# A change to a kernel

A Trainium2 kernel in raw Bass. Each change is traced through the code before it is run; then its result is given, and at the end why.

## The inputs

From the reference program:

~~~python
D_MODEL = 2048
BATCH = 1
SEQ = 256
DEPTH = 1
N_MIXERS = 4
N_META = 16
D_FF = 5632
DEEPNORM_ALPHA = (2 * DEPTH) ** 0.25
DEEPNORM_BETA = (8 * DEPTH) ** -0.25
LN_EPS = 1e-5
RWKV_HEAD_DIM = 64
RWKV_HEADS = D_MODEL // RWKV_HEAD_DIM
RWKV_DECAY_LORA = max(32, int(round(1.8 * D_MODEL ** 0.5 / 32)) * 32)
RWKV_AAA_LORA = max(32, int(round(1.8 * D_MODEL ** 0.5 / 32)) * 32)
RWKV_GATE_LORA = max(32, int(round(0.6 * D_MODEL ** 0.8 / 32)) * 32)
RWKV_GN_EPS = 64e-5
RG_BLOCKS = 16
D_RNN = ((4 * D_MODEL // 3) // (RG_BLOCKS * 8)) * RG_BLOCKS * 8
RG_BLOCK_DIM = D_RNN // RG_BLOCKS
RG_C = 8.0
CONV_W = 4
FOX_HEAD_DIM = 128
FOX_HEADS = D_MODEL // FOX_HEAD_DIM
FOX_BLOCK = 128
ML_HEADS = 8
ML_QK = D_MODEL // 2
ML_V = D_MODEL
ML_DQK = ML_QK // ML_HEADS
ML_DV = ML_V // ML_HEADS
ML_CHUNK = 64
ML_EPS = 1e-6
kernel_name = 'hybrid_interleaved_rwkv7_rglru_fox_mlstm'
~~~

The reference program's inputs, by name, type and shape:

~~~text
x: float32 [1, 256, 2048]
meta_tokens: float32 [16, 2048]
ln_g: float32 [1, 3, 2048]
ln_b: float32 [1, 3, 2048]
ffn_in: float32 [1, 2, 2048, 11264]
ffn_out: float32 [1, 2, 5632, 2048]
rwkv_mix: float32 [6, 2048]
rwkv_w_rkv: float32 [3, 2048, 2048]
rwkv_w0: float32 [2048]
rwkv_w1: float32 [2048, 96]
rwkv_w2: float32 [96, 2048]
rwkv_a0: float32 [2048]
rwkv_a1: float32 [2048, 96]
rwkv_a2: float32 [96, 2048]
rwkv_g1: float32 [2048, 256]
rwkv_g2: float32 [256, 2048]
rwkv_k_k: float32 [2048]
rwkv_k_a: float32 [2048]
rwkv_r_k: float32 [32, 64]
rwkv_gn_g: float32 [2048]
rwkv_gn_b: float32 [2048]
rwkv_w_o: float32 [2048, 2048]
rg_w_in: float32 [2048, 5376]
rg_conv_w: float32 [4, 2688]
rg_conv_b: float32 [2688]
rg_w_a: float32 [16, 168, 168]
rg_b_a: float32 [2688]
rg_w_x: float32 [16, 168, 168]
rg_b_x: float32 [2688]
rg_lambda: float32 [2688]
rg_w_o: float32 [2688, 2048]
fox_w_in: float32 [2048, 6160]
fox_b_f: float32 [16]
fox_w_o: float32 [2048, 2048]
ml_w_in: float32 [2048, 6160]
ml_b_if: float32 [2, 8]
ml_norm_g: float32 [2048]
ml_w_o: float32 [2048, 2048]
~~~

## The kernel

This version passes the check below. Parts that the changes do not touch are left out, as marked.

~~~python
from contextlib import ExitStack
from math import exp
import numpy as np
import concourse.bass as bass
from concourse import mybir
F32 = mybir.dt.float32
F32R = mybir.dt.float32r
ALU = mybir.AluOpType
ACT = mybir.ActivationFunctionType
P = 128
D = 2048
D_FF = 5632
SEQ = 256
N_META = 16
L = SEQ + N_META
# ... lines 16 to 18 left out
CHUNK = 64
PAD = CHUNK - N_META
NCH = (L + PAD) // CHUNK
LP = NCH * CHUNK
# ... lines 23 to 36 left out
def constants():
    p = np.arange(P)
    head, s = p // CHUNK, p % CHUNK
    t = np.arange(CHUNK)
    same = (head[:, None] == np.arange(2)[None, :]).astype(np.float32)[:, :, None]
    c = {
# ... lines 43 to 46 left out
        "bd": same * np.ones((1, 1, CHUNK)),
        "bd_strict": same * (s[:, None] < t[None, :])[:, None, :],
        "incl": s[:, None] <= t[None, :],
        "bd_i": same * (s[:, None] == t[None, :])[:, None, :],
        "restart": np.broadcast_to(np.arange(LP) % CHUNK != 0, (P, LP)),
    }
    for b in [1] + LEVELS:
        up = (s[:, None] // (2 * b) == t[None, :] // (2 * b)) & (s[:, None] // b < t[None, :] // b)
        if b == 1:
            c["offT1"] = same * up[:, None, :]
# ... lines 57 to 59 left out
class Group:
    def __init__(self, weight, column, step, width=WIDE):
        self.weight, self.column, self.step, self.width = weight, column, step, width
class Phase:
    def __init__(self, name, steps, nb, groups, rhs, tok, ready, side=None):
        self.name, self.steps, self.nb, self.groups = name, steps, nb, groups
        self.rhs, self.tok, self.ready, self.side = rhs, tok, ready, side
        self.n = tok.stop - tok.start
        self.kind = name.rstrip("01")
def number(phases):
    block, uses = 0, [0] * RING
    count = {"staged": 0, "pairs": 0, "added": 0, "projected": 0}
    for ph in phases:
# ... lines 73 to 89 left out
        ph.end = block
# ... lines 91 to 93 left out
def rwkv_layer(nc, x, meta, w, vec, const, out):
    with ExitStack() as ctx:
# ... lines 96 to 140 left out
        def tmp(name, *shape):
            t = at(name, [P, *shape], cursor[0])
            cursor[0] += -(-int(np.prod(shape)) * 4 // 32) * 32
            assert cursor[0] <= 4 * XBYTES, (name, cursor[0])
            return t
        def tmp2(name, *shape):
            t = nc.alloc_sbuf_tensor_at(name, [P, *shape], F32, offset=rings0 + cursor[0])
            cursor[0] += -(-int(np.prod(shape)) * 4 // 32) * 32
            assert cursor[0] <= 3 * RING * KB * WIDE * 4, (name, cursor[0])
            return t
        CC, BD = (NCH, CHUNK), (NCH, 2, CHUNK)
        LANES = (0, 1)
        def lanes(alloc, name, *shape):
            return [alloc(f"{name}{q}", *shape) for q in LANES]
        def both(alloc, name, *shape):
# ... lines 156 to 167 stand in the diff
        ZZ, TI = lanes(tmp2, "ZZ", *BD), lanes(tmp2, "TI", *BD)
# ... lines 169 to 178 stand in the diff
        RN = LWD
        RGB = at("RGB", [P, 2, SEQ], 7 * XBYTES + 24 * L)
        RG = [RGB[:, q] for q in LANES]
        YC = [XT[:, q, 0:SEQ] for q in LANES]
        YQ = [SQK[q][:].rearrange("p c t -> p (c t)")[:, CHUNK:] for q in LANES]
# ... lines 184 to 187 left out
        hi_made, lo_made, blocks_multiplied = sem("hi_made"), sem("lo_made"), sem("blocks_multiplied")
# ... lines 189 to 203 left out
        ALL, REAL = slice(0, L), slice(N_META, L)
# ... lines 205 to 215 left out
        def square(name, weight, rhs, tok, ready, side=None):
            return Phase(name, KD // 4, KD // KB, [Group(weight, 0, 2 * WIDE), Group(weight, WIDE, 2 * WIDE)],
                         rhs, tok, ready, side)
# ... lines 219 to 222 left out
        proj_k = square("k", wkv[1], mixed(1, ALL), ALL, mix_ready(0), side=1)
        proj_v = square("v", wkv[2], mixed(0, ALL), ALL, mix_ready(1), side=2)
        proj_r = square("r", wkv[0], mixed(1, REAL), REAL, mix_ready(2))
        w_o = square("w_o", w["rwkv_w_o"], lambda h, k: YA[:, h, k, :], REAL, lambda j: (y_lo_made, KB * (j + 1)))
        in1, out1 = ffn(1, REAL)
        phases = [in0, out0, proj_k, proj_v, proj_r, w_o, in1, out1]
# ... lines 229 to 237 left out
        def load_blocks(sp, ph, between=None):
            def body(t, first):
                for g, grp in enumerate(ph.groups):
                    for j in range(ph.nb):
                        if first and g == 0 and j == AHEAD and between:
                            between()
                        slot = j % RING
                        wait(sp, lo_made, block_of(ph, t, g, j) - 2)
                        rows = grp.weight[j * KB * P:(j + 1) * KB * P, :].rearrange("(k p) n -> p k n", p=P)
                        sp.dma_start(RAW[:, slot, :, 0:grp.width],
                                     rows[:, :, bass.ds(grp.column + t * grp.step, grp.width)])\
                          .then_inc(raw_landed[slot], 16)
            loop(sp, ph, body)
        def split_hi(act, ph, t, g, j):
# ... lines 252 to 254 left out
            wait(act, blocks_multiplied, block_of(ph, t, g, j) - 2)
            nc.scalar.activation(WH[:, slot, :, 0:width], RAW[:, slot, :, 0:width], ACT.Copy).then_inc(hi_made, 1)
        def split_lo(dve, ph, t, g, j):
            slot, width = j % RING, ph.groups[g].width
            dve.wait_ge(hi_made, block_of(ph, t, g, j) + 1)
            wait(dve, blocks_multiplied, block_of(ph, t, g, j) - 2)
# ... lines 261 to 275 left out
        def multiply(pe, ph, before_block=None):
            def body(t, first):
                for g, grp in enumerate(ph.groups):
                    wait_for_banks(pe, ph, t, g)
                    for j in range(ph.nb):
# ... lines 281 to 296 left out
                        mm.then_inc(blocks_multiplied, 1)
# ... lines 298 to 308 left out
        def epilogue_act(act, ph, t, g):
# ... lines 310 to 315 left out
            act.wait_ge(blocks_multiplied, block_of(ph, t, g, ph.nb))
# ... lines 317 to 326 left out
        def epilogue_dve(dve, ph, t, g):
            if ph.kind == "in" and g == 1:
                dve.wait_ge(blocks_multiplied, block_of(ph, t, g, ph.nb))
                dve.wait_ge(stage_filled, ph.staged0 + t + 1)
                wait(dve, h_lo_made, ph.pairs0 + t)
                nc.vector.tensor_tensor(HV[:, :, 0:ph.n], STAGE[:, :, 0:ph.n],
                                        PS[:, 2:4, 0:ph.n], ALU.mult).then_inc(hv_made, 1)
            elif ph.kind in ("out", "w_o"):
                dve.wait_ge(stage_filled, ph.staged0 + 2 * t + g + 1)
                xt = X[:, bass.ds(4 * t + 2 * g, 2), ph.tok]
                nc.vector.scalar_tensor_tensor(out=xt, in0=xt, scalar=ALPHA, in1=STAGE[:, :, 0:ph.n],
                                               op0=ALU.mult, op1=ALU.add).then_inc(residual_added, 1)
# ... lines 339 to 343 left out
        AHEAD = 3
        def with_epilogues(eng, ph, split, epilogue, late=None, side=None, ahead=0, after=None, close=True):
            last = len(ph.groups) - 1
            def body(t, first):
                for g in range(last + 1):
                    for j in range(ph.nb):
                        k = 4 * t + 2 * g + j // 2
                        mixes = side and ph.side is not None and j % 2
                        if mixes and eng is nc.vector:
                            mix_dve(eng, ph.side, k, j // 2)
                        if not (first and g == 0 and j < ahead):
                            split(eng, ph, t, g, j)
                        before = not first or g > 0
                        if j == 1 and before:
                            epilogue(eng, ph, t if g else t - 1, g - 1 if g else last)
                        if j == 2 and before and late and g == 0:
                            late(eng, ph, t - 1)
                        if after and not before:
                            if j == 1:
                                epilogue(eng, after, after.steps - 1, len(after.groups) - 1)
                            if j == 2 and after.kind == "in" and eng is nc.vector:
                                split_hidden(eng, after, after.steps - 1)
                        if mixes:
                            side(eng, ph.side, k, j // 2)
            loop(eng, ph, body)
            if close:
                epilogue(eng, ph, ph.steps - 1, last)
        def mix_tile(dve, to, vector, k):
            return nc.vector.scalar_tensor_tensor(out=to, in0=XX[:, k, :], scalar=PAR[:, V_MIX + vector, bass.ds(k, 1)],
                                                  in1=X[:, k, :], op0=ALU.mult, op1=ALU.add)
        def mix_dve(dve, v, k, half):
            if v == 1:
                dve.wait_ge(lora_summed, KD + 1)
            if v == 2:
                dve.wait_ge(blocks_multiplied, proj_k.end)
# ... lines 379 to 385 left out
        def mix_act(act, v, k, half):
# ... lines 387 to 455 left out
        def ln_dve(dve, n, tok, between=None):
# ... lines 457 to 465 left out
            nc.vector.tensor_scalar(RS[:, 0:N], PS[:, 5, 0:N], LN_EPS, None, ALU.add).then_inc(ln_eps_added, 1)
# ... lines 467 to 469 left out
        def scale_dve(dve, n, k, tok):
            nc.vector.scalar_tensor_tensor(out=X[:, k, tok], in0=X[:, k, tok], scalar=PAR[:, V_LN_G + n, k:k + 1],
                                           in1=RS[:, 0:tok.stop - tok.start], op0=ALU.mult, op1=ALU.mult)\
# ... lines 473 to 496 left out
        def y_lo_dve(dve, k):
            dve.wait_ge(y_hi_made, k + 1)
            nc.vector.tensor_tensor(YA[:, 1, k], KVR[:, 2, k, REAL], YA[:, 0, k].bitcast(F32), ALU.subtract)\
              .then_inc(y_lo_made, 1)
        names = """pair_done lora_landed vectors_picked zw_made za_made zg_made gate_copied w_tanh a_tanh
# ... lines 502 to 508 stand in the diff
        S = {n: sem(n) for n in names}
        NI = KD // 2
        NL = len(LEVELS)
        NY = NCH - 1
        TURNS = [list(range(c, min(c + 4, 3 * NCH))) for c in range(0, 3 * NCH, 4)]
# ... lines 514 to 522 left out
        def spread(ap):
            return ap.rearrange("p c (o t) -> p c o t", o=1).to_broadcast((P, ap.shape[1], 2, CHUNK))
        def masked(name, n=NCH):
            return C[name][:].rearrange("p (o h t) -> p o h t", o=1, h=2).to_broadcast((P, n, 2, CHUNK))
        def incl():
            return C["incl"][:].rearrange("p (o t) -> p o t", o=1).to_broadcast((P, NY, CHUNK))
        def bank(q, b, n):
            return PS[:, 4 * q + b, 0:n]
        def product(q, n, c0=0):
            at_ = 2048 * q + 2 * LP * n
            return FLAT[:, at_ + P * c0:at_ + 2 * LP].rearrange("p (c h t) -> p c h t", h=2, t=CHUNK)
        def each_chunk(q, n, lhs, rhs, c0=0):
            for c in range(c0, NCH):
# ... lines 536 to 543 left out
        def count(i, q, step=0, steps=1):
            return 2 * steps * i + 2 * step + q + 1
# ... lines 546 to 549 left out
                middle(2 * m + 2, 0, False, False)
            middle(NI - 1, 1, False, True)
        def scan_sp(sp):
            def second_lora(i):
                cols = bass.ds(2 * P * i, 2 * P)
                sp.dma_start(LW[0:LORA, 0, :], w["rwkv_w2"][:, cols]).then_inc(S["lora_landed"], 16)
# ... lines 556 to 562 stand in the diff
                second_lora(i)
        def scan_act(act):
            A = nc.scalar.activation
            def w_tanh(f, q):
                act.wait_ge(S["vectors_picked"], count(f, q))
                act.wait_ge(S["zw_made"], count(f, q))
                A(real(LWD[q]), bank(q, 3, L), ACT.Tanh, bias=PP[q][:, W0:W0 + 1], scale=0.5).then_inc(S["w_tanh"], 1)
            def a_tanh(f, q):
                act.wait_ge(S["za_made"], count(f, q))
                A(real(AA[q]), bank(q, 3, L), ACT.Tanh, bias=PP[q][:, A0:A0 + 1], scale=0.5).then_inc(S["a_tanh"], 1)
            def k_squared(f, q):
                act.wait_ge(S["vectors_picked"], count(f, q))
                A(real(SQK[q]), KVR[:, 0, 2 * f + q, :], ACT.Square, scale=PP[q][:, V_KK:V_KK + 1])\
                    .then_inc(S["k_squared"], 1)
            def exps(f, q, parity):
                act.wait_ge(S["cum_made"], count(f, q))
                A(E[parity][q][:, :, 1:CHUNK + 1], CUM[q][:], ACT.Exp).then_inc(S["e_made"], 1)
# ... lines 580 to 586 left out
            def v_double(f, q):
                for h in range(2):
                    rows = slice(HEAD * h, HEAD * (h + 1))
                    A(VBD[q][rows, 0, h, PAD:CHUNK], KVR[rows, 1, 2 * f + q, 0:N_META], ACT.Copy)\
                        .then_inc(S["v_doubled"], 1)
                    A(VBD[q][rows, 1:NCH, h, :], KVR[rows, 1, 2 * f + q, REAL].rearrange("p (c t) -> p c t", c=NY),
                      ACT.Copy).then_inc(S["v_doubled"], 1)
            def take_gram(i, q):
                act.wait_ge(S["lt_masked"], count(i, q))
                act.wait_ge(S["ti_off"], count(i, q))
                A(RAW_RB[q], product(q, 1)[:, 1:NCH, 1], ACT.Copy).then_inc(S["gram_taken"], 1)
                A(RAW_K[q], product(q, 2), ACT.Copy).then_inc(S["gram_taken"], 1)
# ... lines 599 to 611 left out
            def middle(i, parity, first, last):
                def every(step, *arguments):
                    for q in LANES:
                        step(arguments[0], q, *arguments[1:])
                every(take_gram, i)
                if not first:
                    every(gn_square, i - 1)
                every(take_turned, i, 0)
                every(take_turned, i, 1)
                if not first:
                    every(gn_root, i - 1)
                if not last:
                    every(w_tanh, i + 1)
                every(take_turned, i, 2)
                if not last:
                    every(a_tanh, i + 1)
                    every(exps, i + 1, 1 - parity)
                every(take_turned, i, 3)
                if not last:
                    every(k_squared, i + 1)
                for c in range(NCH):
                    for q in LANES:
                        act.wait_ge(S["rhs_ready"], count(i, q, c, NCH))
                        A(square_of(RHS[q]), bank(q, 0, P), ACT.Copy).then_inc(S["rhs_copied"], 1)
                    for q in LANES:
                        act.wait_ge(S["u_ready"], count(i, q, c, NCH))
                        A(square_of(UU[q]), bank(q, 0, P), ACT.Copy).then_inc(S["u_copied"], 1)
                    if c == 0 and not last:
                        every(norm_root, i + 1)
                    if c == 1 and not last:
                        if not first:
                            act.wait_ge(S["pair_done"], count(i - 1, 1))
                        every(gate, i + 1, 1 - parity)
                    if c in (2, 3) and not last:
                        v_double(i + 1, c - 2)
                for q in LANES:
                    act.wait_ge(S["y_ready"], count(i, q, NY - 1, NY))
                    if not first:
                        act.wait_ge(S["pair_done"], count(i - 1, q))
                    A(YC[q].rearrange("p (c t) -> p c t", c=NY),
                      bank(q, 2, NY * P).rearrange("p (c h t) -> p c h t", c=NY, h=2)[:, :, 1], ACT.Copy)\
                        .then_inc(S["y_taken"], 1)
# ... lines 654 to 664 stand in the diff
                gate(0, q, 0)
            iterations(act, middle)
            for q in LANES:
                gn_square(NI - 1, q)
            split_hi(act, w_o, 0, 0, 0)
            for k in range(KB):
# ... lines 671 to 673 left out
            split_hi(act, w_o, 0, 0, 1)
# ... lines 675 to 680 left out
        RAW_RB = [TR[q][:, NCH:NCH + 2].rearrange("p a h t -> p (a h) t") for q in LANES]
        RAW_K = [TR[q][:, 2 * NCH:3 * NCH] for q in LANES]
        def scan_pool(pool):
            PT = nc.gpsimd.tensor_tensor
            def k_double(f, q):
                pool.wait_ge(S["k2_made"], count(f, q))
                pool.wait_ge(S["ei_made"], count(f, q))
                for h in range(2):
                    rows = slice(HEAD * h, HEAD * (h + 1))
                    PT(KBD[q][rows, :, h, :], K2[q][rows], EI[q][rows], ALU.mult).then_inc(S["k_doubled"], 1)
                pool.wait_ge(S["k_doubled"], 2 * count(f, q))
            def make_r(f, q, parity):
                PT(AR[parity][q][:, 1:NCH, 1, :], pair_chunks(2, 2 * f + q), E[parity][q][:, 1:NCH, 1:CHUNK + 1],
                   ALU.mult).then_inc(S["rc_made"], 1)
            def make_b(f, q):
                pool.wait_ge(S["kk_made"], count(f, q))
                PT(real(TH[q]), real(KK[q]), real(AA[q]), ALU.mult).then_inc(S["b_plain"], 1)
            def a_double(f, q, parity):
                pool.wait_ge(S["ac_made"], count(f, q))
                PT(ABD[q][:], spread(AR[parity][q][:, :, 0, :]), masked("bd"), ALU.mult).then_inc(S["a_doubled"], 1)
            def put_out(j, q, parity):
                pool.wait_ge(S["bonus_added"], count(j, q))
# ... lines 703 to 711 stand in the diff
                for q in LANES:
                    PT(GAK[q][:], spread(RAW_K[q][:, :, 0]), masked("bd_strict"), ALU.mult)\
                        .then_inc(S["gak_masked"], 1)
                    PT(GR[q][:, 1:NCH, 2], RAW_K[q][:, 1:NCH, 1], incl(), ALU.mult).then_inc(S["grk_masked"], 1)
            def middle(i, parity, first, last):
# ... lines 717 to 720 left out
                for c in range(1, NY):
                    for q in LANES:
                        end = E[parity][q][:, c, CHUNK:CHUNK + 1].rearrange("p (o t) -> p o t", o=1)
                        pool.wait_ge(S["s_made"], count(i, q, c - 1, NY))
                        PT(SW[q][:], SS[q][:], end.to_broadcast((P, 2, CHUNK)), ALU.mult).then_inc(S["s_decayed"], 1)
# ... lines 726 to 734 left out
                if not last:
                    for q in LANES:
                        pool.wait_ge(S["rhs_ready"], count(i, q, NCH - 1, NCH))
                        a_double(i + 1, q, 1 - parity)
            pool.wait_ge(const_landed, 16 * (len(CONST_COLUMNS) - 1))
# ... lines 740 to 750 stand in the diff
                nc.gpsimd.memset(t[:, :, 0, :], 0.0).then_inc(S["blocks_cleared"], 1)
            pool.wait_ge(S["blocks_cleared"], BLOCKS + 6)
            for q in LANES:
                k_double(0, q)
            for q in LANES:
# ... lines 756 to 763 left out
        def scan_pe(pe):
            M = nc.tensor.matmul
            def make_zw(f, q):
                M(bank(q, 3, L), LW[0:LORA, 0, P * q:P * (q + 1)], LH[0:LORA, 0, :], start=True, stop=True)\
                    .then_inc(S["zw_made"], 1)
            def make_za(f, q):
                pe.wait_ge(S["w_tanh"], count(f, q))
                M(bank(q, 3, L), LW[0:LORA, 1, P * q:P * (q + 1)], LH[0:LORA, 1, :], start=True, stop=True)\
                    .then_inc(S["za_made"], 1)
            def sum_norm(f, q):
                pe.wait_ge(S["a_tanh"], count(f, q))
                pe.wait_ge(S["k_squared"], count(f, q))
                M(bank(q, 3, L), C["head_sum"][:], real(SQK[q]), start=True, stop=True).then_inc(S["norm_summed"], 1)
            def make_zg(f, q):
                pe.wait_ge(S["norm_eps"], count(f, q))
                for k in range(2):
                    mm = M(bank(q, 3, SEQ), LW[:, 2 + k, P * q:P * (q + 1)], LH[:, 2 + k, REAL],
                           start=(k == 0), stop=(k == 1))
                mm.then_inc(S["zg_made"], 1)
            def sum_bonus(f, q):
                pe.wait_ge(S["gate_copied"], count(f, q))
                pe.wait_ge(S["bonus_rk_made"], count(f, q))
                M(bank(q, 3, SEQ), C["head_sum"][:], flat(SQK[q])[:, CHUNK:LP], start=True, stop=True)\
# ... lines 787 to 793 left out
            def turn(i, q, r):
# ... lines 795 to 798 left out
                for j, n in enumerate(TURNS[r]):
                    mm = nc.tensor.transpose(bank(q, 3, 512)[:, P * j:P * (j + 1)],
                                             matrix((VBD, BBD, KBD)[n // NCH][q], n % NCH), C["ident"][:])
# ... lines 802 to 815 left out
            def beside(i, l, half, first, last):
                for q in LANES:
# ... lines 818 to 834 left out
                    if (l, half) == (3, 0):
                        if not last:
                            pe.wait_ge(S["w_tanh"], count(i + 1, q))
# ... lines 838 to 841 left out
                    if (l, half) == (4, 0):
                        if not last:
                            pe.wait_ge(S["a_tanh"], count(i + 1, q))
                        turn(i, q, 3)
                    if (l, half) == (4, 1) and not last:
                        pe.wait_ge(S["turned_taken"], count(i, q, 3, len(TURNS)))
                        sum_norm(i + 1, q)
            def levels(i, first, last):
                for l in range(NL):
# ... lines 851 to 859 stand in the diff
                            .then_inc(S["z_ready"], 1)
# ... lines 861 to 866 stand in the diff
                            .then_inc(S["t_ready"], 1)
                    beside(i, l, 1, first, last)
            def chunks(i, parity, last):
                V, B, K = 0, NCH, 2 * NCH
                for c in range(NCH):
                    y = [bank(q, 2, NY * P)[:, P * (c - 1):P * c] for q in LANES]
                    for q in LANES:
                        if c == 0:
                            pe.wait_ge(S["turned_taken"], count(i, q, len(TURNS) - 1, len(TURNS)))
                            pe.wait_ge(S["grk_masked"], count(i, q))
                            pe.wait_ge(S["tt_added"], count(i, q, NL - 1, NL))
# ... lines 878 to 880 left out
                        else:
                            pe.wait_ge(S["s_made"], count(i, q, c - 1, NY))
                            M(bank(q, 0, P), matrix(ABD[q], c), square_of(SS[q]), start=False, stop=True)\
                                .then_inc(S["rhs_ready"], 1)
                    for q in LANES:
                        if c:
                            M(y[q], square_of(SS[q]), matrix(AR[parity][q], c), start=True, stop=False)
                            M(y[q], matrix(TR[q], V + c), GR[q][:, c, 1:3].rearrange("p g t -> p (g t)"),
                              start=False, stop=False)
                        pe.wait_ge(S["rhs_copied"], count(i, q, c, NCH))
                        M(bank(q, 0, P), matrix(TT[q], c), square_of(RHS[q]), start=True, stop=True)\
                            .then_inc(S["u_ready"], 1)
                    for q in LANES:
                        if c < NY:
                            M(bank(q, 1, P), matrix(TR[q], K + c), matrix(TR[q], V + c), start=True, stop=False)
                        pe.wait_ge(S["u_copied"], count(i, q, c, NCH))
                        if c < NY:
                            M(bank(q, 1, P), matrix(TR[q], B + c), square_of(UU[q]), start=False, stop=True)\
                                .then_inc(S["s_ready"], 1)
                        if c:
                            M(y[q], square_of(UU[q]), GR[q][:, c, 0:2].rearrange("p g t -> p (g t)"),
# ... lines 902 to 914 left out
            pe.wait_ge(projected, proj_r.projected0 + KD // 2)
            pe.wait_ge(S["lora_landed"], 48)
            for step in (make_zw, make_za, sum_norm, make_zg, sum_bonus):
                for q in LANES:
                    step(0, q)
            iterations(pe, middle)
            for step in (gn_mean, gn_var):
                for q in LANES:
                    step(NI - 1, q)
            for q in LANES:
                pe.wait_ge(S["gn_eps"], count(NI - 1, q))
        def scan_dve(dve):
            TTEN, TS, STT = nc.vector.tensor_tensor, nc.vector.tensor_scalar, nc.vector.scalar_tensor_tensor
# ... lines 928 to 930 left out
            def decay(f, q):
                dve.wait_ge(S["w_tanh"], count(f, q))
                TS(real(LWD[q]), real(LWD[q]), -DECAY / 2, -DECAY / 2, ALU.mult, ALU.add).then_inc(S["decay_made"], 1)
            def cumulate(f, q):
                dve.wait_ge(S["decay_made"], count(f, q))
                nc.vector.tensor_tensor_scan(flat(CUM[q]), C["restart"][:], flat(LWD[q]), 0.0,
                                             ALU.mult, ALU.add).then_inc(S["cum_made"], 1)
            def halve_a(f, q):
                dve.wait_ge(S["a_tanh"], count(f, q))
                TS(real(AA[q]), real(AA[q]), 0.5, 0.5, ALU.mult, ALU.add).then_inc(S["a_made"], 1)
            def scale_ka(f, q):
                dve.wait_ge(S["a_made"], count(f, q))
                dve.wait_ge(S["vectors_picked"], count(f, q))
                TS(real(TH[q]), real(AA[q]), 1.0, PP[q][:, V_KA:V_KA + 1], ALU.subtract, ALU.mult)\
                    .then_inc(S["ka_made"], 1)
            def make_k2(f, q):
                dve.wait_ge(S["ka_made"], count(f, q))
                STT(out=real(K2[q]), in0=real(TH[q]), scalar=1.0, in1=KVR[:, 0, 2 * f + q, :],
                    op0=ALU.add, op1=ALU.mult).then_inc(S["k2_made"], 1)
            def norm_eps(f, q):
                dve.wait_ge(S["norm_summed"], count(f, q))
                dve.wait_ge(S["cum_made"], count(f, q))
                TS(real(RN[q]), bank(q, 3, L), 1e-12, None, ALU.add).then_inc(S["norm_eps"], 1)
# ... lines 954 to 956 left out
            def make_kk(f, q):
                dve.wait_ge(S["norm_inverted"], count(f, q))
                STT(out=real(KK[q]), in0=KVR[:, 0, 2 * f + q, :], scalar=PP[q][:, V_KK:V_KK + 1],
                    in1=real(RN[q]), op0=ALU.mult, op1=ALU.mult).then_inc(S["kk_made"], 1)
            def bonus_rk(f, q):
                dve.wait_ge(S["norm_eps"], count(f, q))
                dve.wait_ge(S["k2_made"], count(f, q))
                STT(out=SQK[q][:, 1:NCH], in0=pair_chunks(2, 2 * f + q), scalar=PP[q][:, V_RK:V_RK + 1],
                    in1=K2[q][:, 1:NCH], op0=ALU.mult, op1=ALU.mult).then_inc(S["bonus_rk_made"], 1)
            def make_a(f, q, parity):
                dve.wait_ge(S["kk_made"], count(f, q))
                dve.wait_ge(S["e_made"], count(f, q))
                STT(out=AR[parity][q][:, :, 0, :], in0=KK[q][:], scalar=-1.0, in1=E[parity][q][:, :, 0:CHUNK],
                    op0=ALU.mult, op1=ALU.mult).then_inc(S["ac_made"], 1)
            def b_double(f, q):
                dve.wait_ge(S["ei_made"], count(f, q))
                dve.wait_ge(S["b_plain"], count(f, q))
                for h in range(2):
                    rows = slice(HEAD * h, HEAD * (h + 1))
                    TTEN(BBD[q][rows, :, h, :], TH[q][rows], EI[q][rows], ALU.mult).then_inc(S["b_doubled"], 1)
            def bonus(f, q, parity):
                dve.wait_ge(S["bonus_ready"], count(f, q))
                TTEN(BN[parity][q], KVR[:, 1, 2 * f + q, REAL], bank(q, 3, SEQ), ALU.mult)\
                    .then_inc(S["bonus_scaled"], 1)
            def gn_centre(j, q):
                dve.wait_ge(S["gn_mean"], count(j, q))
                TTEN(YC[q], YC[q], bank(q, 3, SEQ), ALU.subtract).then_inc(S["gn_centred"], 1)
            def gn_eps(j, q):
                dve.wait_ge(S["gn_var"], count(j, q))
                TS(RG[q], bank(q, 3, SEQ), GN_EPS, None, ALU.add).then_inc(S["gn_eps"], 1)
# ... lines 987 to 989 left out
            def gn_scale(j, q):
                dve.wait_ge(S["gn_inverted"], count(j, q))
                STT(out=YC[q], in0=YC[q], scalar=PAR[:, V_GN_G, bass.ds(2 * j + q, 1)], in1=RG[q],
                    op0=ALU.mult, op1=ALU.mult).then_inc(S["gn_scaled"], 1)
            def add_bonus(j, q, parity):
                dve.wait_ge(S["gn_scaled"], count(j, q))
                dve.wait_ge(S["bonus_scaled"], count(j, q))
                STT(out=YC[q], in0=YC[q], scalar=PAR[:, V_GN_B, bass.ds(2 * j + q, 1)], in1=BN[parity][q],
                    op0=ALU.add, op1=ALU.add).then_inc(S["bonus_added"], 1)
            def mask_gram(i):
                for q in LANES:
                    dve.wait_ge(S["gram_ready"], count(i, q))
# ... lines 1002 to 1011 stand in the diff
            def beside(i, l, half, parity, first, last):
                if (l, half) == (0, 1):
                    if not first:
                        every(gn_centre, i - 1)
                    if not last:
                        every(pick, i + 1)
                if (l, half) == (1, 1) and not first:
                    every(gn_eps, i - 1)
                if (l, half) == (2, 1) and not first:
                    gn_invert(i - 1, 0)
                if (l, half) == (3, 0) and not last:
                    every(decay, i + 1)
                    every(cumulate, i + 1)
# ... lines 1025 to 1027 left out
                if (l, half) == (4, 0):
                    if not first:
                        gn_scale(i - 1, 1)
                        every(add_bonus, i - 1, 1 - parity)
                    if not last:
                        every(halve_a, i + 1)
            def levels(i, parity, first, last):
                for l in range(NL):
                    c0 = first_chunk(l)
                    for q in LANES:
# ... lines 1038 to 1048 stand in the diff
                        if l < NL - 1:
                            TTEN(TI[q][:, c0:NCH], TI[q][:, c0:NCH], product(q, 1, c0), ALU.add)\
                                .then_inc(S["ti_added"], 1)
                        TTEN(TT[q][:, c0:NCH], TT[q][:, c0:NCH], product(q, 0, c0), ALU.add)\
                            .then_inc(S["tt_added"], 1)
                    beside(i, l, 1, parity, first, last)
            def chunks(i, parity, last):
                f = i + 1
                if not last:
                    every(norm_eps, f)
                    every(scale_ka, f)
                for c in range(NY):
                    for q in LANES:
                        s = bank(q, 1, P).rearrange("p (h t) -> p h t", h=2)
                        end = E[parity][q][:, c, CHUNK:CHUNK + 1]
                        dve.wait_ge(S["s_ready"], count(i, q, c, NY))
                        if c == 0:
                            TS(SS[q][:], s, end, None, ALU.mult).then_inc(S["s_made"], 1)
                        else:
                            dve.wait_ge(S["s_decayed"], count(i, q, c - 1, NY - 1))
                            STT(out=SS[q][:], in0=s, scalar=end, in1=SW[q][:], op0=ALU.mult, op1=ALU.add)\
                                .then_inc(S["s_made"], 1)
                    if c == 0 and not last:
                        every(make_k2, f)
                        every(bonus_rk, f)
                    if c == 1 and not last:
                        norm_invert(f, 0)
                        make_kk(f, 0)
                    if c == 2 and not last:
# ... lines 1078 to 1086 stand in the diff
                chunks(i, parity, last)
            dve.wait_ge(projected, proj_r.projected0 + KD // 2)
            dve.wait_ge(S["pads_cleared"], PADS)
            dve.wait_ge(S["ones_set"], 4)
            every(pick, 0)
            for step in (decay, cumulate, halve_a, scale_ka, norm_eps, make_k2, bonus_rk, norm_invert, make_kk):
                every(step, 0)
            dve.wait_ge(S["blocks_cleared"], BLOCKS + 6)
            every(make_a, 0, 0)
            every(b_double, 0)
            every(bonus, 0, 0)
            iterations(dve, middle)
            for step in (gn_centre, gn_eps):
                every(step, NI - 1)
# ... lines 1101 to 1104 left out
            for step in (gn_invert, gn_scale):
                every(step, NI - 1)
            every(add_bonus, NI - 1, 1)
            for k in range(2 * KB, KD):
                y_lo_dve(dve, k)
        with nc.Block() as block:
            @block.sync
            def _(sp):
# ... lines 1113 to 1118 left out
                sp.dma_start(C["ident"][:], const["ident"]).then_inc(ident_landed, 16)
                for n, (dst, src) in enumerate(tokens):
                    sp.dma_start(dst, src).then_inc(tokens_landed[n // 4], 16)
                def vectors_and_constants():
                    row = 0
                    for v in vec:
                        for n in range(v.shape[0]):
                            r = row + n
                            sp.dma_start(VROWS[KD * (r % 8):KD * (r % 8) + KD, r // 8, :],
                                         v[n].rearrange("(k p) -> k p", p=P)).then_inc(vectors_landed, 16)
                        row += v.shape[0]
                    for name in const:
                        if name != "ident":
                            sp.dma_start(C[name][:], const[name]).then_inc(const_landed, 16)
                load_blocks(sp, in0, vectors_and_constants)
                load_blocks(sp, out0)
                column = 0
                for name, width in (("rwkv_w1", LORA), ("rwkv_a1", LORA), ("rwkv_g1", GATE)):
                    sp.dma_start(LORA1[:, :, column:column + width], w[name].rearrange("(k p) n -> p k n", p=P))\
                      .then_inc(lora1_landed, 16)
                    column += width
                for ph in (proj_k, proj_v, proj_r):
                    load_blocks(sp, ph)
                scan_sp(sp)
                sp.wait_ge(S["tt_added"], KD * NL)
                for ph in phases[-3:]:
                    load_blocks(sp, ph)
                for i in range(8):
                    kg, tt = i // 2, i % 2
                    sp.wait_ge(*out_copied(i))
                    cols = slice(4 * P * kg, 4 * P * (kg + 1))
                    sp.dma_start(out[P * tt:P * (tt + 1), cols], OUT[:, tt, cols]).then_inc(out_stored, 16)
                sp.wait_ge(out_stored, 8 * 16)
# ... lines 1152 to 1158 left out
            def _(act):
                for kg in range(4):
# ... lines 1161 to 1168 left out
                    if kg < AHEAD:
                        split_hi(act, in0, 0, 0, kg)
                with_epilogues(act, in0, split_hi, epilogue_act, ahead=AHEAD, close=False)
                with_epilogues(act, out0, split_hi, epilogue_act, after=in0)
                ln_act(act, 0, ALL)
                for k in range(KD):
                    shift_act(act, 0, k, ALL)
                for k in range(KD):
# ... lines 1177 to 1184 stand in the diff
                with_epilogues(act, w_o, split_hi, epilogue_act, ahead=2, close=False)
                split_hi(act, in1, 0, 0, 0)
                split_hi(act, in1, 0, 0, 1)
                epilogue_act(act, w_o, w_o.steps - 1, 1)
                ln_act(act, 1, REAL, lambda: split_hi(act, in1, 0, 0, 2))
# ... lines 1190 to 1195 left out
                with_epilogues(act, in1, split_hi, epilogue_act, ahead=AHEAD, close=False)
                with_epilogues(act, out1, split_hi, epilogue_act, after=in1)
# ... lines 1198 to 1204 left out
            def _(dve):
                for kg in range(4):
# ... lines 1207 to 1212 left out
                    if kg < AHEAD:
                        split_lo(dve, in0, 0, 0, kg)
                with_epilogues(dve, in0, split_lo, epilogue_dve, late=split_hidden, ahead=AHEAD, close=False)
                with_epilogues(dve, out0, split_lo, epilogue_dve, after=in0)
# ... lines 1217 to 1220 left out
                nc.vector.tensor_scalar(HALF[:], PAR[:, V_W0:V_W0 + 2], 0.5, None, ALU.mult).then_inc(params_halved, 1)
                ln_dve(dve, 0, ALL)
                lora_dve(dve)
                for k in range(KD + 1):
# ... lines 1225 to 1228 left out
                    if k and k % KB == 0 and k // KB <= AHEAD:
                        split_lo(dve, proj_k, 0, 0, k // KB - 1)
                with_epilogues(dve, proj_k, split_lo, epilogue_dve, side=mix_lo_dve, ahead=AHEAD)
                with_epilogues(dve, proj_v, split_lo, epilogue_dve, side=mix_lo_dve)
                with_epilogues(dve, proj_r, split_lo, epilogue_dve)
                scan_dve(dve)
                with_epilogues(dve, w_o, split_lo, epilogue_dve, ahead=2, close=False)
# ... lines 1236 to 1244 left out
                with_epilogues(dve, in1, split_lo, epilogue_dve, late=split_hidden, ahead=AHEAD, close=False)
                with_epilogues(dve, out1, split_lo, epilogue_dve, after=in1)
# ... lines 1247 to 1253 left out
            def _(pe):
# ... lines 1255 to 1282 left out
                for ph in (proj_k, proj_v, proj_r):
# ... lines 1284 to 1317 left out
~~~

## The check

Each version is built for the chip and then run in the instruction-level simulator with its race detector on. The run must end, and the outputs must be finite and agree with the reference within bounds. A version can fail by a data race, a semaphore race, a deadlock, NaN or inf, wrong values, a read of memory that it has not written, or a refusal by the build. The simulator fills memory that was never written with NaN and refuses most reads of bytes that still belong to an earlier tile. The race detector takes semaphore waits and drains, with what follows from them, as order. Queue order serves between TensorE's matmuls and transposes, except in the row-tile case below; on another engine it does not order a compute instruction's write after an earlier compute instruction's read, whatever the distance. It also counts as data races, when nothing orders them, two engines on one PSUM bank and 32-partition quadrant, reads included; two matmuls from different row tiles of one tiling mode into one bank and quadrant; and two Pool instructions in which different Q7 cores both read or both write the same 16 partitions, the cores being counted from each operand's start partition. A wait on an engine's compute instruction covers its earlier compute instructions. Most reads of SBUF or PSUM bytes last written under another tensor's name are refused, padding included.

## Change 1, to the kernel above

~~~diff
--- before.py
+++ after.py
@@ -156,12 +156,13 @@
             return [lanes(alloc, name + parity, *shape) for parity in ("even", "odd")]
         BBD, KBD, VBD = (lanes(tmp, n, *BD) for n in ("BBD", "KBD", "VBD"))
         LWD, TH, KK, K2 = (lanes(tmp, n, *CC) for n in ("LWD", "TH", "KK", "K2"))
-        E = both(tmp, "E", NCH, CHUNK + 1)
+        LW = tmp("LW", 4, 2 * P)
         assert cursor[0] <= 2 * XBYTES
+        E = [lanes(tmp, "Eeven", NCH, CHUNK + 1)]
         AA, SQK, CUM, EI = (lanes(tmp, n, *CC) for n in ("AA", "SQK", "CUM", "EI"))
         TT, ABD = lanes(tmp, "TT", *BD), lanes(tmp, "ABD", *BD)
         TR = lanes(tmp, "TR", 3 * NCH, 2, CHUNK)
-        SS, SW = lanes(tmp, "SS", 2, CHUNK), lanes(tmp, "SW", 2, CHUNK)
+        SS = lanes(tmp, "SS", 2, CHUNK)
         PP = lanes(tmp, "PP", NVEC + 2)
         cursor[0] = 0
         LT = lanes(tmp2, "LT", *BD)
@@ -169,10 +170,10 @@
         RHS = lanes(tmp2, "RHS", 2, CHUNK)
         assert cursor[0] <= RING * KB * WIDE * 4
         cursor[0] = RING * KB * WIDE * 4
+        E.append(lanes(tmp2, "Eodd", NCH, CHUNK + 1))
         AR = both(tmp2, "AR", *BD)
         GAK, GR = lanes(tmp2, "GAK", *BD), lanes(tmp2, "GR", NCH, 3, CHUNK)
-        LW = tmp2("LW", 4, 2 * P)
-        UU = lanes(tmp2, "UU", 2, CHUNK)
+        UU, SW = lanes(tmp2, "UU", 2, CHUNK), lanes(tmp2, "SW", 2, CHUNK)
         odd_bonus, odd_gate = lanes(tmp2, "BNodd", SEQ), lanes(tmp2, "GGodd", SEQ)
         BN = [[STAGE[:, q, 0:SEQ] for q in LANES], [t[:] for t in odd_bonus]]
         GG = [[HV[:, q, 0:SEQ] for q in LANES], [t[:] for t in odd_gate]]
@@ -502,7 +503,7 @@
             decay_made a_made k_squared norm_summed norm_eps norm_rooted norm_inverted kk_made cum_made e_made
             ei_made ac_made rc_made b_plain ka_made k2_made b_doubled a_doubled k_doubled v_doubled bonus_rk_made
             turned_ready turned_taken gram_ready lt_masked gak_masked grb_masked grk_masked gram_taken
-            ti_off ti_first tt_off tt_first z_ready z_masked t_ready ti_added tt_added
+            ti_off ti0_first ti1_first tt_off tt_first z_ready z_masked t_ready ti_added tt_added
             rhs_ready rhs_copied u_ready u_copied y_ready s_ready s_made s_decayed y_taken
             gn_mean gn_centred gn_squared gn_var gn_eps gn_rooted gn_inverted gn_scaled
             bonus_ready bonus_scaled bonus_added blocks_cleared pads_cleared ones_set""".split()
@@ -556,7 +557,7 @@
                 sp.dma_start(LW[0:LORA, 1, :], w["rwkv_a2"][:, cols]).then_inc(S["lora_landed"], 16)
                 sp.dma_start(LW[:, 2:4, :], w["rwkv_g2"].rearrange("(k p) n -> p k n", p=P)[:, :, cols])\
                   .then_inc(S["lora_landed"], 16)
-            sp.wait_ge(blocks_multiplied, proj_r.end)
+            sp.wait_ge(blocks_multiplied, proj_v.end)
             second_lora(0)
             with sp.Fori(1, NI) as i:
                 sp.wait_ge(S["zg_made"], count(i - 1, 1))
@@ -654,11 +655,13 @@
             act.wait_ge(S["pads_cleared"], PADS)
             act.wait_ge(S["blocks_cleared"], BLOCKS)
             act.wait_ge(S["ones_set"], 4)
-            for step in (k_squared, v_double, w_tanh, a_tanh):
+            for step in (w_tanh, a_tanh, k_squared):
                 for q in LANES:
                     step(0, q)
             for q in LANES:
                 exps(0, q, 0)
+            for q in LANES:
+                v_double(0, q)
             for q in LANES:
                 norm_root(0, q)
             for q in LANES:
@@ -703,9 +706,8 @@
                 pool.wait_ge(S["gate_copied"], count(j, q))
                 PT(KVR[:, 2, 2 * j + q, REAL], YC[q], GG[parity][q], ALU.mult).then_inc(S["pair_done"], 1)
             def mask_gram(i):
-                for q in LANES:
-                    pool.wait_ge(S["ti_off"], count(i, q))
-                    PT(TI[q][:], TI[q][:], masked("bd_i"), ALU.add).then_inc(S["ti_first"], 1)
+                pool.wait_ge(S["ti_off"], count(i, 0))
+                PT(TI[0][:], TI[0][:], masked("bd_i"), ALU.add).then_inc(S["ti0_first"], 1)
                 for q in LANES:
                     pool.wait_ge(S["gram_taken"], 2 * count(i, q))
                     PT(GR[q][:, 1:NCH, 1], RAW_RB[q], incl(), ALU.mult).then_inc(S["grb_masked"], 1)
@@ -740,11 +742,11 @@
             pool.wait_ge(blocks_multiplied, proj_v.end)
             for t in (*LWD, *TH, *KK, *K2):
                 nc.gpsimd.memset(t[:, 0, 0:PAD], 0.0).then_inc(S["pads_cleared"], 1)
-            for t in (*E[0], *E[1]):
-                nc.gpsimd.memset(t[:, :, 0:1], 1.0).then_inc(S["ones_set"], 1)
             for t in (*BBD, *KBD, *VBD):
                 nc.gpsimd.memset(t[:], 0.0).then_inc(S["blocks_cleared"], 1)
             pool.wait_ge(blocks_multiplied, proj_r.end)
+            for t in (*E[0], *E[1]):
+                nc.gpsimd.memset(t[:, :, 0:1], 1.0).then_inc(S["ones_set"], 1)
             for t in (*AR[0], *AR[1]):
                 nc.gpsimd.memset(t[:, 0, 1, :], 0.0).then_inc(S["blocks_cleared"], 1)
             for t in GR:
@@ -851,9 +853,8 @@
                     c0 = first_chunk(l)
                     for q in LANES:
                         if l == 0:
-                            pe.wait_ge(S["tt_first"], count(i, q))
-                            pe.wait_ge(S["ti_first"], count(i, q))
-                            pe.wait_ge(S["gram_taken"], 2 * count(i, q))
+                            pe.wait_ge(S[f"ti{q}_first"], i + 1)
+                            pe.wait_ge(S["gram_taken"], 2 * count(i, q) - 1)
                         else:
                             pe.wait_ge(S["tt_added"], count(i, q, l - 1, NL))
                         each_chunk(q, 0, lambda c: matrix(LT[q], c), lambda c: matrix(TI[q], c), c0)\
@@ -861,6 +862,9 @@
                     beside(i, l, 0, first, last)
                     for q in LANES:
                         pe.wait_ge(S["z_masked"], count(i, q, l, NL))
+                        if l == 0:
+                            pe.wait_ge(S["tt_first"], count(i, q))
+                            pe.wait_ge(S["gram_taken"], 2 * count(i, q))
                         if l < NL - 1:
                             each_chunk(q, 1, lambda c: matrix(TT[q], c), lambda c: matrix(ZZ[q], c), c0)
                         each_chunk(q, 0, lambda c: matrix(ZZ[q], c), lambda c: matrix(TT[q], c), c0)\
@@ -1002,10 +1006,15 @@
                     TTEN(LT[q][:], spread(product(q, 1)[:, :, 0]), masked("bd_strict"), ALU.mult)\
                         .then_inc(S["lt_masked"], 1)
                     TTEN(TI[q][:], product(q, 0), masked("off1"), ALU.mult).then_inc(S["ti_off"], 1)
-                    dve.wait_ge(S["lt_masked"], count(i, q))
-                    TTEN(TT[q][:], LT[q][:], masked("offT1"), ALU.mult).then_inc(S["tt_off"], 1)
-                    dve.wait_ge(S["tt_off"], count(i, q))
-                    TTEN(TT[q][:], TT[q][:], masked("bd_i"), ALU.add).then_inc(S["tt_first"], 1)
+                    if q == 0:
+                        first_tt(i, 0)
+                dve.wait_ge(S["ti_off"], count(i, 1))
+                TTEN(TI[1][:], TI[1][:], masked("bd_i"), ALU.add).then_inc(S["ti1_first"], 1)
+            def first_tt(i, q):
+                dve.wait_ge(S["lt_masked"], count(i, q))
+                TTEN(TT[q][:], LT[q][:], masked("offT1"), ALU.mult).then_inc(S["tt_off"], 1)
+                dve.wait_ge(S["tt_off"], count(i, q))
+                TTEN(TT[q][:], TT[q][:], masked("bd_i"), ALU.add).then_inc(S["tt_first"], 1)
             def every(step, *arguments):
                 for q in LANES:
                     step(arguments[0], q, *arguments[1:])
@@ -1038,11 +1047,13 @@
                         dve.wait_ge(S["z_ready"], count(i, q, l, NL))
                         TTEN(ZZ[q][:, c0:NCH], product(q, 0, c0), masked(f"off{LEVELS[l]}", NCH - c0), ALU.mult)\
                             .then_inc(S["z_masked"], 1)
+                        if (l, q) == (0, 0):
+                            first_tt(i, 1)
                     beside(i, l, 0, parity, first, last)
                     for q in LANES:
                         dve.wait_ge(S["t_ready"], count(i, q, l, NL))
                         if l == 0:
-                            dve.wait_ge(S["ti_first"], count(i, q))
+                            dve.wait_ge(S[f"ti{q}_first"], i + 1)
                             dve.wait_ge(S["tt_first"], count(i, q))
                         else:
                             dve.wait_ge(S["tt_added"], count(i, q, l - 1, NL))
@@ -1078,9 +1089,10 @@
                         norm_invert(f, 1)
                         make_kk(f, 1)
                     if c == 3 and not last:
-                        every(make_a, f, 1 - parity)
-                        every(b_double, f)
-                        every(bonus, f, 1 - parity)
+                        for q in LANES:
+                            make_a(f, q, 1 - parity)
+                            b_double(f, q)
+                            bonus(f, q, 1 - parity)
             def middle(i, parity, first, last):
                 mask_gram(i)
                 levels(i, parity, first, last)
@@ -1177,8 +1189,8 @@
                     mix_act(act, 0, k, k % 2)
                     if k % KB == KB - 1 and k // KB < AHEAD:
                         split_hi(act, proj_k, 0, 0, k // KB)
+                with_epilogues(act, proj_k, split_hi, epilogue_act, side=mix_act, ahead=AHEAD, close=False)
                 lora_act(act)
-                with_epilogues(act, proj_k, split_hi, epilogue_act, side=mix_act, ahead=AHEAD, close=False)
                 with_epilogues(act, proj_v, split_hi, epilogue_act, side=mix_act, after=proj_k, close=False)
                 with_epilogues(act, proj_r, split_hi, epilogue_act, after=proj_v)
                 scan_act(act)
~~~

### Trace

1. The hunks in order.
- Layout: `LW` moves into `tmp`. `E` splits into `Eeven` (`tmp`) and `Eodd` (`tmp2`). `SW` moves to `tmp2`.
- Names: `ti_first` becomes `ti0_first` and `ti1_first`.
- `scan_sp`: the first `LW` load waits for `proj_v.end` instead of `proj_r.end`.
- `scan_act`: the prologue runs the tanhs first and `v_double` after `exps`.
- Pool: `mask_gram` finishes only `TI[0]`. The E memsets move after `proj_r.end`.
- PE `levels`: the z product waits for `ti{q}_first` and `gram_taken` 2·count−1; `tt_first` and the full `gram_taken` are awaited before the t product.
- DVE: `first_tt` is split out and lane 1's runs inside level 0. DVE finishes `TI[1]`. The c == 3 work is ordered lane by lane.
- ACT: `lora_act` moves after proj_k.

2. Space in `tmp`. L = 272 and LP = 320, so NCH = 5. XBYTES is taken as 16·272·4 = 17408.
- Six BD tiles of 2560 give 15360, eight CC tiles of 1280 bring 25600, and `LW` (4096) brings 29696, within 34816.
- `Eeven` is 2·1312, giving 32320. Eight CC tiles give 42560, `TT` and `ABD` 52800, `TR` 68160, `SS` 69184.
- The limit is 69632, leaving 448 bytes for two `PP` tiles, or 56 floats each. NVEC is not printed; the old layout reached 68736 before `PP`, so growth is 448. The printed parameter vectors suggest far fewer than 56, so it fits.

3. Space in `tmp2`. The first ring holds 15360 + 1024 = 16384, consistent with RING·KB·WIDE·4 = 16384. Then `Eodd` ends at 19008, `AR` at 29248, `GAK` at 34368, `GR` at 42048, `UU` and `SW` at 44096, and the odd bonus and gate tiles at 48192, under 49152.

4. Is `LW` loaded over live bytes? It ends at 29696, inside the first two XBYTES. Proj_v reads `mixed(0)`, while proj_k and proj_r read `mixed(1)`. If these are the two halves in order (that allocation is left out), the bytes are free after proj_v, which is what Pool's passing memsets of the same area use. `sp.wait_ge(blocks_multiplied, proj_v.end)` closes it. Later loads still wait for `zg_made`.

5. `Eodd` takes the first bytes of the second ring, which would be slot 0 of `WH`. Before the scan, its memset follows `proj_r.end`, and `exps` follow `ones_set` 4. At the end, `split_hi(act, w_o, 0, 0, 0)` can overwrite it while the last iteration is odd and uses `E[1]`. Is that ordered? ACT first runs `gn_square(NI - 1, q)`, downstream of DVE's `gn_centre`, which follows all DVE `chunks` reads. DVE in turn awaited `s_decayed` up to c−1 = NY−2, covering Pool's reads of E. The write is behind the last use. Slot 1 now reaches `ARodd0`, as before; its PE reads precede `gn_mean`.

6. `SW` at 43072 to 44096 would lie in `WL` slot 2. The w_o phase pre-splits only two blocks (`ahead=2`), and DVE is itself the last reader of `SW`, with its later `gn_centre` chain through PE in between. No early overwrite appears.

7. ACT prologue. PE issues zw for both lanes, then za after `w_tanh`, then `sum_norm` after `a_tanh` and `k_squared`. ACT now follows exactly this order. `exps` needs `cum_made`, which needs only `w_tanh`. `v_double` depends on nothing later, so no cycle arises.

8. TI counters. Lane 0: DVE increments `ti_off` to 2i+1, Pool adds and increments `ti0_first` to i+1. Lane 1: DVE waits for 2i+2, adds, and increments `ti1_first` to i+1. PE and DVE wait for i+1 (1, 4, 8 at i = 0, 3, 7). Each semaphore has one producer. `LT[q]` precedes `ti_off` on DVE, so z sees it too.

9. TT. z reads `LT` and `TI` only. The t product waits for `tt_first`. DVE issues `first_tt(i, 1)` after masking lane 0's z, before it waits for lane 1's z; PE issues both z products without TT. No deadlock.

10. `gram_taken`. ACT copies RB then K per lane: 4i+1, 4i+2, 4i+3, 4i+4. The wait 2·count−1 gives 4i+1 and 4i+3, each after RB. Product 0 covers columns 0 to 640 (banks 0 and 1); the K copy reads 1280 to 1920 (banks 2 and 3). The PSUM page of the Trainium skill makes bank and quadrant the unit of collision, and these are disjoint. The t product writes product 1, up to 1280, in bank 2; there PE waits for the full count.

11. Question: does PE's `beside(i, 0, 0)`, now ahead of the full count, write bank 3 of lane 1 while ACT still copies K? Those lines are left out. The printed tail alternates: a turn at (4,0), `sum_norm` at (4,1), a `w_tanh` wait at (3,0). ACT takes `gn_square`, turns 0 and 1, `gn_root`, `w_tanh`, turn 2; DVE centres at (0,1) and does `gn_eps` at (1,1). This agrees with statistics in half 1 (`gn_mean` at (0,1)) and turns in half 0 from (1,0), leaving (0,0) empty. By (0,1) the full wait has passed. The printed lines show no race, but this stays the largest doubt.

12. The c == 3 order. `bonus(f, 0)` now precedes `make_a(f, 1)`. It needs `sum_bonus`, which needs `gate_copied` and `bonus_rk_made`, neither depending on lane 1's `make_a` or `b_double`. Counts still rise lane 0 then lane 1.

13. `lora_act` after proj_k. DVE's mix waits for `lora_summed`, whose name and KD+1 count point to PE's sums. Its PSUM banks and PE's wait are left out; printed epilogues use banks 2 and 3, LN bank 5. The scan's PE waits for the last `projected`; if ACT increments that in its epilogue, it covers `lora_act`. No printed line waits for `lora_act` during proj_k, so no cycle is shown.

14. Weighing: space, counters and the moved bytes close. The riskiest new access is PE's early z product beside ACT's K copy; bank separation and the later `pe.wait_ge(S["gram_taken"], 2 * count(i, q))` close it. Left-out doubts are PE's `beside` at (0,0) and the lora banks. The forecast is a pass.

Verdict before the run: it passes the check (chance of passing: 73 in 100).

### Result

The version passed the check.

## Why change 1 passed

A near version failed with a semaphore race:

~~~text
SemaphoreRace: DVE (I-5302) increments semaphore 190:ti_first from 1 to 2 and is not ordered after PE (I-10089)'s wait for it >= 1, which can be met by Pool (I-1338) (incremented it to 1) and also by this update: on hardware the wait may pass after either.
~~~

From that version to this one (the hunks that bear on the fault; 5 others are left out):

~~~diff
--- before.py
+++ after.py
@@ -503,5 +504,5 @@
             ei_made ac_made rc_made b_plain ka_made k2_made b_doubled a_doubled k_doubled v_doubled bonus_rk_made
             turned_ready turned_taken gram_ready lt_masked gak_masked grb_masked grk_masked gram_taken
-            ti_off ti_first tt_off tt_first z_ready z_masked t_ready ti_added tt_added
+            ti_off ti0_first ti1_first tt_off tt_first z_ready z_masked t_ready ti_added tt_added
             rhs_ready rhs_copied u_ready u_copied y_ready s_ready s_made s_decayed y_taken
             gn_mean gn_centred gn_squared gn_var gn_eps gn_rooted gn_inverted gn_scaled
@@ -705,5 +708,5 @@
             def mask_gram(i):
                 pool.wait_ge(S["ti_off"], count(i, 0))
-                PT(TI[0][:], TI[0][:], masked("bd_i"), ALU.add).then_inc(S["ti_first"], 1)
+                PT(TI[0][:], TI[0][:], masked("bd_i"), ALU.add).then_inc(S["ti0_first"], 1)
                 for q in LANES:
                     pool.wait_ge(S["gram_taken"], 2 * count(i, q))
@@ -851,5 +854,5 @@
                     for q in LANES:
                         if l == 0:
-                            pe.wait_ge(S["ti_first"], count(i, q))
+                            pe.wait_ge(S[f"ti{q}_first"], i + 1)
                             pe.wait_ge(S["gram_taken"], 2 * count(i, q) - 1)
                         else:
@@ -1007,5 +1010,5 @@
                         first_tt(i, 0)
                 dve.wait_ge(S["ti_off"], count(i, 1))
-                TTEN(TI[1][:], TI[1][:], masked("bd_i"), ALU.add).then_inc(S["ti_first"], 1)
+                TTEN(TI[1][:], TI[1][:], masked("bd_i"), ALU.add).then_inc(S["ti1_first"], 1)
             def first_tt(i, q):
                 dve.wait_ge(S["lt_masked"], count(i, q))
@@ -1051,5 +1054,5 @@
                         dve.wait_ge(S["t_ready"], count(i, q, l, NL))
                         if l == 0:
-                            dve.wait_ge(S["ti_first"], count(i, q))
+                            dve.wait_ge(S[f"ti{q}_first"], i + 1)
                             dve.wait_ge(S["tt_first"], count(i, q))
                         else:
~~~

The place most easily broken is the handover of the first `TI`. Lane 0 is now finished by Pool, `PT(TI[0][:], TI[0][:], masked("bd_i"), ALU.add).then_inc(S["ti0_first"], 1)`, and lane 1 by DVE, `TTEN(TI[1][:], TI[1][:], masked("bd_i"), ALU.add).then_inc(S["ti1_first"], 1)`. Each engine has its own semaphore, and PE waits with `pe.wait_ge(S[f"ti{q}_first"], i + 1)`, so value i + 1 can only come from the one producer of that lane.

In the near version both engines incremented `ti_first`, and PE waited for `count(i, q)`: 1 for lane 0 and 2 for lane 1 at i = 0. Nothing orders Pool's add against DVE's. The message names exactly this: PE's wait for >= 1 "can be met by Pool (I-1338)" and also by DVE (I-5302). Had DVE arrived first, PE could have multiplied `TI[0]` before Pool's add (not run on a chip). The message fits this rule: an increment that a wait did not count, and by which the wait can also be met, races with it when it is ordered neither after the wait nor after the increments that the wait counted.

In the kernel before the change, `ti_first` had one producer, Pool, incrementing in lane order. The layout moves, the `LW` load and the reordered prologue also stand between the two versions, but the message does not concern them.

The trace in hindsight. Step 8 decided it: `ti0_first` has only Pool and `ti1_first` only DVE, each reaching i + 1, and the passing run agrees.

Recounted, the sums 69184, 48192 and the `gram_taken` values 4i+1 to 4i+4 hold.

Among the steps resting on left-out lines or a guess are 2 (NVEC and XBYTES), 3 (ring size), 4 (the two halves of `mixed`), 5 and 6 (which ring slot lies where), 11 (what PE's `beside` does at (0, 0)) and 13 (the banks of `lora_act`). The pass settles for the simulator that the build accepts the space and that no race shows in 11 or 13. It does not show which unseen line orders them.

To carry over. When a change splits the producers of one counting semaphore between two engines, check for each wait whether the other engine's increment could reach the value first; if the wait does not count that increment, and it is ordered neither after the wait nor after the increments that the wait counted, add such an order, raise the waited value so that the wait counts that increment too, or give each producer its own semaphore and recount the waited values.
